# A change to a kernel

A Trainium2 kernel in raw Bass. Each change is traced through the code before it is run; then its result is given, and at the end why.

## The inputs

From the reference program:

~~~python
D_MODEL = 1024
BATCH = 1
SEQ = 512
DEPTH = 2
DEC_BATCH = 8
DEC_SEQ = 8
PAST_LEN = 256
PAGE_SIZE = 128
HEAD_DIM = 64
CONV_K = 4
RMS_EPS = 1e-6
MLP_HIDDEN = 4 * D_MODEL
QUERY_BLOCK = 128
N_AB = (DEPTH + 1) // 2
N_CD = DEPTH // 2
SSM_HEADS = D_MODEL // 64
SSM_HEAD_DIM = 64
SSM_INNER = SSM_HEADS * SSM_HEAD_DIM
SSM_GROUPS = 2
SSM_STATE = 128
SSM_CONV_DIM = SSM_INNER + 2 * SSM_GROUPS * SSM_STATE
SSM_CHUNK = 128
NSA_HEADS = D_MODEL // 64
NSA_KV_HEADS = 2
NSA_REP = NSA_HEADS // NSA_KV_HEADS
NSA_BLOCK = 64
NSA_TOPK = 16
NSA_WINDOW = 512
NSA_CMP_HIDDEN = 256
GDN_HEADS = D_MODEL // 128
GDN_HEAD_DIM = 128
GDN_WIDTH = GDN_HEADS * GDN_HEAD_DIM
GDN_CHUNK = 64
DIL_PATTERNS = ((128, 1), (512, 4), (2048, 16))
DIL_GROUPS = len(DIL_PATTERNS)
DIL_HEADS_PER_GROUP = 8
AB_IN = SSM_INNER + SSM_CONV_DIM + SSM_HEADS + NSA_HEADS * HEAD_DIM + 6 * NSA_KV_HEADS * HEAD_DIM + 3 * NSA_HEADS
AB_MIX = SSM_INNER + NSA_HEADS * HEAD_DIM
NEG = -1e30
~~~

The reference program's inputs, by name, type and shape:

~~~text
x_prompt: float32 [1, 512, 1024]
x_sample: float32 [8, 8, 1024]
cache_ssm_conv: float32 [1, 8, 3, 1536]
state_ssm: float32 [1, 8, 16, 64, 128]
cache_nsa_kv: float32 [1, 20, 128, 4, 2, 64]
cache_nsa_win_kv: float32 [1, 8, 256, 2, 2, 64]
cache_gdn_conv: float32 [1, 8, 3, 3072]
state_gdn: float32 [1, 8, 8, 128, 128]
cache_dil0_kv: float32 [1, 8, 128, 2, 8, 64]
cache_dil1_kv: float32 [1, 8, 256, 2, 8, 64]
cache_dil2_kv: float32 [1, 8, 256, 2, 8, 64]
page_table: int32 [8, 2]
norm_mix_pre: float32 [2, 1024]
norm_mix_post: float32 [2, 1024]
norm_mlp_pre: float32 [2, 1024]
norm_mlp_post: float32 [2, 1024]
mlp_w1: float32 [2, 1024, 4096]
mlp_w2: float32 [2, 4096, 1024]
ab_w_in: float32 [1, 1024, 4416]
ab_w_out: float32 [1, 2048, 1024]
ssm_conv_w: float32 [1, 4, 1536]
ssm_conv_b: float32 [1, 1536]
ssm_dt_bias: float32 [1, 16]
ssm_a_log: float32 [1, 16]
ssm_d: float32 [1, 16]
ssm_norm_w: float32 [1, 1024]
nsa_pe_k: float32 [1, 64, 64]
nsa_pe_v: float32 [1, 64, 64]
nsa_ck_w1: float32 [1, 4096, 256]
nsa_ck_w2: float32 [1, 256, 64]
nsa_cv_w1: float32 [1, 4096, 256]
nsa_cv_w2: float32 [1, 256, 64]
cd_w_in: float32 [1, 1024, 8720]
cd_w_out: float32 [1, 1536, 1024]
gdn_conv_w: float32 [1, 4, 3072]
gdn_dt_bias: float32 [1, 8]
gdn_a_log: float32 [1, 8]
gdn_norm_w: float32 [1, 128]
~~~

## The kernel

This version passes the check below. Parts that the changes do not touch are left out, as marked.

~~~python
from contextlib import ExitStack, contextmanager
import numpy as np
import concourse.bass as bass
from concourse import mybir
F32 = mybir.dt.float32
F32R = mybir.dt.float32r
I32 = mybir.dt.int32
ALU = mybir.AluOpType
ACT = mybir.ActivationFunctionType
AX = mybir.AxisListType
P = 128
D = 1024
KT = D // P
SEQ = 512
NB, NS = 8, 8
TS = NB * NS
NT = SEQ // P
TT = NT + 1
TOK = SEQ + TS
HALF = TOK // 2
TP = TT * P
# ... lines 22 to 34 left out
GH = 8
GW = 1024
DH = 8
DW = DH * HD
# ... lines 39 to 47 left out
WIDE = 512
# ... lines 49 to 51 left out
Z_BANKS = (0, 1, 4, 5, 2, 3, 6, 7)
DG = 3
LATE_Q = 4
TILES = [(t, P if t < NT else TS) for t in range(TT)]
# ... lines 56 to 59 left out
        self.eng, self.sem, self.n = eng, sem, 0
# ... lines 61 to 75 left out
def stage(nc, *names):
    at = nc.next_id()
    sems = [nc.alloc_semaphore(f"{name}_{at}") for name in names]
    clear_spent(nc)
    with nc.Block() as block:
        yield (block, *sems)
    SPENT.extend(sems)
def bc(ap, axis, n):
    u = ap.unsqueeze(axis)
    shape = list(u.shape)
    shape[axis] = n
# ... lines 87 to 94 left out
    K.at = {}
# ... lines 96 to 162 left out
    K.chunks = plan
    K.end, K.split_at, K.split_chunks = [], [], []
    done = 0
    for n, (_, _, units, split, _) in enumerate(plan):
# ... lines 167 to 171 left out
    K.hi_sent = K.lo_sent = 0
# ... lines 173 to 176 left out
    K.high_slot, K.high_free, held = [], [], {}
# ... lines 178 to 189 left out
def fill_ring(K, sp, last):
    while K.issued <= min(last, len(K.chunks) - 1):
# ... lines 192 to 194 left out
        kt, cols, _, _, parts = K.chunks[n]
        W = slot(K.WR, n, RING, kt, cols)
# ... lines 197 to 199 left out
def chunk_wait(K, pe, n):
    kt, cols = K.chunks[n][:2]
    pe.wait_ge(K.w_landed[n % RING], landed(K, n))
    return slot(K.WR, n, RING, kt, cols)
def split_high(K, act, last):
    while K.hi_sent < len(K.split_chunks) and K.split_chunks[K.hi_sent] <= last:
        i = K.hi_sent
        n = K.split_chunks[i]
        used = K.chunks[n][0] * K.chunks[n][1]
        act.wait_ge(K.w_landed[n % RING], landed(K, n))
        if K.high_free[i] is not None:
            act.wait_ge(K.mm, K.end[K.high_free[i]])
        act.copy(high_slot(K, i, used), K.WR[:, n % RING, 0:used]).then_inc(K.hi, 1)
        K.hi_sent += 1
def split_low(K, pool, last):
    while K.lo_sent < len(K.split_chunks) and K.split_chunks[K.lo_sent] <= last:
# ... lines 216 to 218 left out
        pool.wait_ge(K.hi, i + 1)
        pool.tensor_tensor(K.WRr[:, n % RING, 0:used], K.WR[:, n % RING, 0:used],
                           high_slot(K, i, used).bitcast(F32), ALU.subtract).then_inc(K.lo, 1)
        K.lo_sent += 1
def split_wait(K, pe, n):
    kt, cols = K.chunks[n][:2]
    i = K.split_at[n]
    pe.wait_ge(K.lo, i + 1)
    return high_slot(K, i, kt * cols).rearrange("p (k n) -> p k n", k=kt), slot(K.WRr, n, RING, kt, cols)
# ... lines 228 to 234 left out
def first_norm(nc, K, HW, rowp):
    XS = K.YT[:, 0:KT, :].rearrange("p k n -> p (k n)").rearrange("p (t d) -> p t d", t=TT)
    table = K.table
    with ExitStack() as ctx:
        SQ = ctx.enter_context(nc.sbuf_tensor("fn_sq", [P, 2, TOK], F32))
# ... lines 240 to 248 stand in the diff
            def _(sp):
                sp.wait_ge(K.table_in, 16)
                for b in range(NB):
                    for n in range(PAGES):
# ... lines 253 to 258 left out
            def _(pe):
# ... lines 260 to 263 left out
                for k in range(KT):
                    if k >= 3:
                        x_copied(pe, k - 3)
                    for t, n in TILES:
# ... lines 268 to 276 left out
                for k in range(KT):
                    pe.wait_ge(hi_done, k + 1)
                    pe.wait_ge(lo_done, k + 1)
# ... lines 280 to 288 left out
            def _(act):
                for i, r in enumerate((K.ssm_a_log, K.ssm_dt_bias, K.ssm_d)):
                    act.dma_start(rowp[:, i, :], r[0].partition_broadcast(P)).then_inc(heads_in, 16)
                for k in range(KT):
                    if k % 2:
                        act.wait_ge(turned, k + 1)
                        act.copy(K.XT[:, k, 0:TOK], K.PSF[:, (k % 3) * 1024:(k % 3) * 1024 + TOK]).then_inc(x_act, 1)
# ... lines 296 to 299 left out
                split_high(K, act, K.at["sconv"])
# ... lines 301 to 304 left out
                for k in range(KT):
                    act.wait_ge(h_done, k + 1)
                    act.copy(K.HH[:, k, 0:TOK], K.HT[:, k, 0:TOK]).then_inc(hi_done, 1)
                act.wait_ge(heads_in, 48)
                act.activation(rowp[:, 0, :], rowp[:, 0, :], ACT.Exp)
            @block.vector
            def _(dve):
# ... lines 312 to 323 left out
                            dve.wait_ge(added, k - 1)
                            dve.tensor_tensor(SS[:], SS[:], SQ[:, (k - 1) % 2, :], ALU.add).then_inc(added, 1)
                dve.wait_ge(rs_done, 1)
# ... lines 327 to 333 stand in the diff
                                                 ALU.mult, ALU.mult).then_inc(h_done, 1)
                    if k >= 1:
                        dve.wait_ge(hi_done, k)
                        dve.tensor_tensor(K.HTr[:, k - 1, 0:TOK], K.HT[:, k - 1, 0:TOK], K.HH[:, k - 1, 0:TOK].bitcast(F32),
# ... lines 338 to 349 stand in the diff
        for a, b in ((ah, bh), (ah, bl), (al, bh)):
            last = pe.matmul(out, a, b, start=(n == 0), stop=(n == 3 * len(terms) - 1))
            n += 1
    return last
def proj_matmuls(K, pe, W, at, pair):
    wh, wl = W
    c = slice(at * P, (at + 1) * P)
    for b in range(2):
        x = slice(b * HALF, (b + 1) * HALF)
        last = split_products(pe, K.PS[:, 2 * pair + b, 0:HALF],
                              [((wh[:, k, c], wl[:, k, c]), (K.HH[:, k, x], K.HTr[:, k, x])) for k in range(KT)])
    return last
def wide_matmuls(K, pe, W, t, bank, half, ks=range(KT // 2)):
    wh, wl = W
    rows, n = TILES[t][1], wh.shape[2]
    x = slice(t * P, t * P + rows)
# ... lines 366 to 375 stand in the diff
    for u in units:
        for e in done_by:
            done_by[e].append(done_by[e][-1] + (u[3] == e))
# ... lines 379 to 384 left out
    first = K.end[units[0][0] - 1]
    with stage(nc, f"{name}_act", f"{name}_dve") as (block, act_done, dve_done):
        sem = {"act": act_done, "dve": dve_done}
# ... lines 388 to 398 left out
        def _(pe):
            held = {}
            for i, (chunk, mode, at, eng, _) in enumerate(units):
                if i < wide_ahead:
                    continue
# ... lines 404 to 406 left out
                if 2 * i <= ahead or i == wide_ahead or units[i - 1][0] != chunk:
                    W = split_wait(K, pe, chunk)
                banks = (2 * place[i], 2 * place[i] + 1) if mode == "T" else (place[i],)
                if mode != 1:
                    for b in banks:
                        if b in held:
                            e, n = held[b]
                            pe.wait_ge(sem[e], n)
# ... lines 415 to 446 left out
def initialise(nc, K):
    with ExitStack() as ctx:
        def tmp(name, shape, dt=I32):
            return ctx.enter_context(nc.sbuf_tensor(name, shape, dt))
# ... lines 451 to 519 left out
        self.rows, self.groups = rows, groups
# ... lines 521 to 551 left out
class LevelMasks:
    def __init__(self, nc, ctx):
        self.diff, self.xr, self.fi, self.pi, self.t1, self.t2, self.lo = (
            ctx.enter_context(nc.sbuf_tensor(f"l_{n}", [P, P], I32)) for n in ("diff", "xr", "fi", "pi", "t1", "t2", "lo"))
# ... lines 556 to 570 left out
class DilatedMasks:
    def __init__(self, nc, ctx):
        def tmp(name, shape):
            return ctx.enter_context(nc.sbuf_tensor(f"j_{name}", shape, I32))
        self.diff, self.t1, self.t2 = (tmp(n, [P, P]) for n in ("diff", "t1", "t2"))
        self.step, self.half = tmp("step", [P, 1]), tmp("half", [P, 1])
# ... lines 577 to 623 left out
    for to, at, n in cols:
# ... lines 625 to 630 left out
        last = pe.transpose(K.PS[:, bank, c * n:(c + 1) * n], rows[0:n, c * P:(c + 1) * P], K.ident[0:n, 0:n])
    return last
def half_projection(K, pe, W, at, pair, b):
    wh, wl = W
# ... lines 635 to 637 left out
def project_conv(nc, K, name, first, n_ch, HW, bias, SX, keep, work, state, qk=None, decays=None, ahead=0):
# ... lines 639 to 644 left out
    before = K.end[first - 1] if first else 0
# ... lines 646 to 648 left out
    rows, out_p, out_s, cols = state
# ... lines 650 to 653 left out
    with stage(nc, f"{name}_raw", f"{name}_kept", f"{name}_tap", f"{name}_conv",
# ... lines 655 to 677 left out
        def _(pe):
# ... lines 679 to 683 left out
            for u in range(ahead // 2, n_ch + n_more):
                if u % 2 == 0 or 2 * u <= ahead:
                    W = split_wait(K, pe, first + u // 2)
# ... lines 687 to 831 left out
        last = pe.transpose(K.PS[0:27, 5 + c // 4, (c % 4) * P:(c % 4 + 1) * P], keep[:, c, :], K.ident[:])
    return last
def store_conv_state(K, sp, rows, out_p, out_s, cols):
    for to, at, n in cols:
# ... lines 836 to 838 left out
def units_ahead(K, pe, W, halves, pair=None):
    for at, b in halves:
        last = half_projection(K, pe, W, at, at if pair is None else pair, b)
        if b:
            last.then_inc(K.mm, 1)
def half_width_products(K, pe, W, n, bank):
    wh, wl = W
    for b in range(2):
        last = split_products(pe, K.PS[0:n, bank + b, 0:HALF],
                              [((wh[:, k, :], wl[:, k, :]), (K.HH[:, k, half_of(b)], K.HTr[:, k, half_of(b)])) for k in range(KT)])
# ... lines 849 to 886 left out
def ssd_tiles(nc, K, SX, Y, dt, la, dlast, acs, eacs, rowp, h0a):
    with ExitStack() as ctx:
        def sb(name, shape):
            return ctx.enter_context(nc.sbuf_tensor(name, shape, F32))
# ... lines 891 to 1118 left out
def ssd_sample(nc, K, Y, la, eacs, xdw, Btok, H, tmp, h0T, CTm, low, h0, request_state, chunk):
    HP = SH // 2
    GROUPS = 4
    with ExitStack() as ctx:
# ... lines 1123 to 1127 left out
        with stage(nc, "lax_ready", "bm_ready", "turned", "t_copied", "yoff_done", "cd_mm", "cd_ready", "s_mm", "s_read",
# ... lines 1129 to 1145 left out
            def _(pe):
                def turn(b):
# ... lines 1148 to 1198 left out
                W = split_wait(K, pe, chunk)
                for t in range(Z_AHEAD):
                    wide_matmuls(K, pe, W, t, Z_BANKS[t], 0).then_inc(K.mm, 1)
# ... lines 1202 to 1234 left out
                    for b in (2 * i, 2 * i + 1):
                        sp.dma_start(request_state(K.o_ssm_s, b), h0[b]).then_inc(K.state_out, 16)
                K.n_state_out += NB + 1
def ssm_gate(nc, K, Y, chunk):
# ... lines 1239 to 1248 stand in the diff
                sp.wait_ge(K.state_out, 16 * K.n_state_out)
            @block.gpsimd
            def _(pool):
                masks.draw(pool)
                split_low(K, pool, chunk + 4)
            @block.tensor
            def _(pe):
# ... lines 1256 to 1285 stand in the diff
def ssm_norm(nc, K, Y, chunk):
    with ExitStack() as ctx:
        SQ = ctx.enter_context(nc.sbuf_tensor("n_sq", [P, D], F32))
        ss = ctx.enter_context(nc.sbuf_tensor("n_ss", [P, TT], F32))
        nw = ctx.enter_context(nc.sbuf_tensor("n_w", [P, KT], F32))
        with stage(nc, "sq_done", "rs_link", "rs_done", "h_ready", "t_done", "yt_copied", "nw_in") as (
# ... lines 1292 to 1299 left out
            def _(act):
# ... lines 1301 to 1307 left out
                split_high(K, act, chunk + 1)
# ... lines 1309 to 1322 left out
            def _(pe):
                W = split_wait(K, pe, chunk)
                for u in range(KV_AHEAD - 1):
                    wide_matmuls(K, pe, W, u, KV_AHEAD + u, 0).then_inc(K.mm, 1)
                for t in range(TT):
# ... lines 1328 to 1334 left out
                    if t < KT // 2:
                        last = wide_matmuls(K, pe, W, KV_AHEAD - 1, 2 * KV_AHEAD - 1, 0, (t,))
# ... lines 1337 to 1339 left out
def nsa(nc, K):
    with ExitStack() as ctx:
        def sb(name, shape):
            return ctx.enter_context(nc.sbuf_tensor(name, shape, F32))
        QT = sb("a_QT", [P, REP, TOK])
        KV = sb("a_KV", [P, TT, 768])
# ... lines 1346 to 1352 left out
        def q_out(c):
            def evac(eng, pair, at):
                return copy_on(eng, in_halves(QT[:, 2 * c + at, :]), both_halves(K, pair))
            return evac
        def kv_out(c):
# ... lines 1358 to 1363 stand in the diff
                return eng.activation(GT[0:n, t, :], K.PS[0:n, bank, 768 - c0:width], ACT.Sigmoid)
            return evac
        units = []
# ... lines 1367 to 1373 stand in the diff
        def block_rows(sp, kv, g, at, src):
            sp.dma_start(rows[kv][g * RG + at:g * RG + at + src.shape[0]].rearrange("p (s d) -> p s d", d=HD), src)\
              .then_inc(K.rows_in, 16)
        def sync(sp, act_done, dve_done, done_by):
# ... lines 1378 to 1388 left out
            sp.dma_start(K.o_nsa_kv_p[0, 0].rearrange("(t p) k g d -> p t (k g d)", p=P), KV[:, 0:NT, 0:512]).then_inc(K.state_out, 16)
            sp.dma_start(K.o_nsa_kv_s[0].rearrange("b s k g d -> (b s) (k g d)"), KV[0:TS, NT, 0:512]).then_inc(K.state_out, 16)
            sp.dma_start(K.o_nsa_win_p[0, 0].rearrange("(t p) k g d -> p t (k g d)", p=P), KV[:, 0:NT, 512:768]).then_inc(K.state_out, 16)
            for b in range(NB):
                sp.dma_start(K.o_nsa_win_s[0, b, PAST - NS:].rearrange("s k g d -> s (k g d)"),
                             KV[b * NS:(b + 1) * NS, NT, 512:768]).then_inc(K.state_out, 16)
# ... lines 1395 to 1410 left out
def nsa_compress(nc, K, chunk, rows, pe_rows, w2, QT, KV, KTT, KCT, VC, VCZ, PCT, GT):
# ... lines 1412 to 1425 left out
    with stage(nc, "pe_turned", "k_turned", "k_copied", "turned", "t_copied", "hid_silu", "hid_turned", "hid_copied", "out_mm",
# ... lines 1427 to 1442 left out
        def _(pe):
# ... lines 1444 to 1452 left out
            def products(kv, c):
                W = chunk_wait(K, pe, chunk + 4 * kv + c)
# ... lines 1455 to 1560 left out
    rows = K.HF[:].rearrange("p k n -> p (k n)")[:, 1024 * b:1024 * (b + 1)] if b < 5 else \
# ... lines 1562 to 1568 left out
def nsa_prompt(nc, K, QT, KV, KTT, VCZ, PCT, GT, VC, GS):
    units = [(m, i, j) for m in range(REP) for i in range(NT) for j in range(2)]
    N = len(units)
    with ExitStack() as ctx:
        def sb(name, shape):
            return ctx.enter_context(nc.sbuf_tensor(name, shape, F32))
# ... lines 1575 to 1579 left out
        with stage(nc, "s_mm", "nm_ready", "exp_done", "r_ready", "p_even", "p_odd", "turned", "t_act", "t_dve", "pv_done",
# ... lines 1581 to 1616 left out
            def _(pe):
# ... lines 1618 to 1626 left out
                def turn(u):
# ... lines 1628 to 1737 left out
def nsa_sample(nc, K, KV, KTT, KCT, GS):
# ... lines 1739 to 1742 left out
    with ExitStack() as ctx:
        def sb(name, shape):
            return ctx.enter_context(nc.sbuf_tensor(name, shape, F32))
# ... lines 1746 to 1755 left out
        with stage(nc, "k_turned", "k_copied", "c_mm", "c_ready", "c_exp", "s_mm", "nm_ready", "exp_done", "p_ready",
# ... lines 1757 to 1763 left out
            def _(pe):
# ... lines 1765 to 1777 left out
                def scores(b):
# ... lines 1779 to 1782 left out
                    for j, (new, old) in enumerate(((0, NS), (PAST, 0))):
                        bank = 2 + 2 * (b % 2) + j
# ... lines 1785 to 1801 left out
                def turn(b):
# ... lines 1803 to 1896 left out
class Norms:
    def __init__(self, nc, ctx, name, M, post, pre, bank):
        self.M, self.post, self.pre, self.bank = M, post, pre, bank
        (self.sq1, self.ss1, self.ones, self.link, self.rs, self.scaled, self.x_new, self.sq2, self.ss2, self.h,
         self.hh, self.hl) = (ctx.enter_context(nc.semaphore(f"{name}_{s}")) for s in (
# ... lines 1902 to 1923 left out
def chain_x(K, dve, C, b, ks, n=None):
# ... lines 1925 to 1941 left out
def chain_add(K, pool, C, b, ks=range(1, KT)):
# ... lines 1943 to 1967 left out
def half_product(K, pe, out, wh, wl, c, b, C=None):
# ... lines 1969 to 1977 left out
def first_pair(K, pe, outs, wh, wl, C):
# ... lines 1979 to 1985 left out
    for j, out in enumerate(outs):
        c = slice(j * P, (j + 1) * P)
        for k in range(KT):
            pe.wait_ge(C.hl, k + 1)
            last = pe.matmul(out, wh[:, k, c], K.HTr[:, k, x], start=False, stop=(k == KT - 1))
        last.then_inc(K.mm, 1)
def layer_tail(nc, K, layer, parts):
# ... lines 1993 to 1996 left out
    before = K.end[mix - 1]
# ... lines 1998 to 2004 left out
    final_mm = K.end[up0 + 2 * order.index((False, LAST - 1))]
    def up_at(r, j):
        first = K.end[up0 + 2 * order.index((True, r)) - 1]
        return first + (4 + j if r == 0 else j) + 1
    def down_at(r, o):
        return K.end[up0 + 2 * order.index((False, r)) - 1] + o + 1
    with ExitStack() as ctx:
        def sb(name, shape, dt=F32):
            return ctx.enter_context(nc.sbuf_tensor(f"lt{layer}_{name}", shape, dt))
# ... lines 2014 to 2016 left out
        K.WX = sb("WX", [P, 2, KT * CW], F32R)
        AH, ACC = high_low("AH", [P, NA, TOK])
        SQ1 = sb("SQ1", [P, 2, 2, HALF])
        K.SS1, K.SS2 = sb("SS1", [P, 2, HALF]), sb("SS2", [P, 2, HALF])
        K.SQ2 = sb("SQ2", [P, 4, HALF])
        A = Norms(nc, ctx, f"mid{layer}", K.HT, 4 + 2 * layer, 2 * layer + 1, 6)
        Z = Norms(nc, ctx, f"end{layer}", ACC, 5 + 2 * layer, 2, 0)
        def hidden(r, j):
            o = 8 * (r % 2) + j
            return K.YTr[:, o, 0:TOK], K.YTr[:, o + 4, 0:TOK]
# ... lines 2027 to 2035 stand in the diff
            YO = K.HT[:].rearrange("p k n -> p (k n)").rearrange("p (t d) -> p t d", t=TT)
            @block.sync
            def _(sp):
# ... lines 2039 to 2041 left out
                if layer == 0:
                    sp.wait_ge(Z.x_new, 2 * KT)
                    sp.dma_start(K.x_mid, K.XT[:, :, 0:TOK]).then_inc(K.x_in, 16)
                    fill_ring(K, sp, gz + 3 + RING)
                else:
                    for t, n in TILES:
                        sp.wait_ge(y_act, t + 1)
                        sp.wait_ge(y_dve, t + 1)
# ... lines 2050 to 2053 left out
            def _(pe):
                def mix_product(o, b, c, W, first):
                    k0, kt = sum(parts[:c]), parts[c]
                    wh, wl = W
                    col, x = slice((o % 2) * P, (o % 2 + 1) * P), half_of(b)
                    for k in range(kt):
# ... lines 2060 to 2062 left out
                        for m, (w, y) in enumerate(((wh, AH), (wh, K.YTr), (wl, AH))):
# ... lines 2064 to 2067 left out
                for q in range(3):
                    for c in range(NC):
                        W = split_wait(K, pe, mix + q * NC + c)
# ... lines 2071 to 2079 left out
                for b in range(2):
                    for c in range(NC):
                        W = split_wait(K, pe, mix + 3 * NC + c)
# ... lines 2083 to 2093 left out
                for j, b in up_halves[2:]:
                    if b:
                        pe.wait_ge(relu_done, j + 1)
                    wh, wl = split_wait(K, pe, up0 + j // 2)
# ... lines 2098 to 2101 left out
                def up(r):
                    for half in range(2):
                        wh, wl = split_wait(K, pe, up0 + 2 * order.index((True, r)) + half)
# ... lines 2105 to 2115 left out
                def down(r):
                    pe.wait_ge(high_done, 4 * (r + 1))
                    pe.wait_ge(low_done, 4 * (r + 1))
                    for half in range(1 if r == LAST - 1 else 2):
                        wh, wl = split_wait(K, pe, up0 + 2 * order.index((False, r)) + half)
# ... lines 2121 to 2142 left out
                if layer == 0:
# ... lines 2144 to 2147 left out
                    for i, (j, b) in enumerate(z_halves):
# ... lines 2149 to 2154 left out
                        wh, wl = split_wait(K, pe, gz + j // 2)
# ... lines 2156 to 2159 left out
                    for j in (6, 7):
                        if j == 6:
                            wh, wl = split_wait(K, pe, gz + 3)
# ... lines 2163 to 2179 left out
            def _(act):
# ... lines 2181 to 2248 left out
                def square_acc(i):
                    o, b = i % KT, i // KT
                    act.wait_ge(acc_done, final_acc + final.index((LAST, o, b)) + 1)
                    if i >= 4:
                        act.wait_ge(Z.ss1, i - 3)
                    act.activation(SQ1[:, (i % 4) // 2, i % 2, :], ACC[:, o, half_of(b)], ACT.Square).then_inc(Z.sq1, 1)
# ... lines 2255 to 2257 left out
                if layer == 0:
                    chain_square(K, act, Z, 0, (0, 1))
                    for i in range(KT):
                        square_acc(KT + i)
                        if i + 2 < KT:
                            chain_square(K, act, Z, 0, (i + 2,))
                        if i == 4:
                            split_high(K, act, gz)
                    split_high(K, act, gz + 1)
                    chain_rms_both(K, act, Z)
                    chain_high(K, act, Z, 0)
                    split_high(K, act, gz + 2)
                    chain_square(K, act, Z, 1, range(8))
                    chain_rms(K, act, Z, 1, 4)
                    chain_high(K, act, Z, 1)
                    for i, (j, b) in enumerate(z_halves):
                        act.wait_ge(K.mm, z_first + i + 1)
                        act.activation(K.YT[:, j, half_of(b)], K.PS[:, z_banks[i], 0:HALF], ACT.Silu).then_inc(z_out, 1)
                        if i == 8:
                            split_high(K, act, gz + 3)
                    split_high(K, act, gz + 4)
                    for j in (6, 7):
                        act.wait_ge(K.mm, z_first + j + 7)
                        b = 4 + 2 * (j % 2)
                        act.activation(in_halves(K.YT[:, j, 0:TOK]), K.PS[:, b:b + 2, 0:HALF], ACT.Silu).then_inc(z_out, 1)
                else:
                    for i in range(KT):
                        square_acc(KT + i)
                    chain_rms(K, act, Z, 1, 2)
                    for t, n in TILES:
                        act.wait_ge(turned, t + 1)
                        o = 2048 + (t % 2) * D
# ... lines 2290 to 2299 stand in the diff
                    if b == 0:
                        split_low(K, pool, up0 + 1)
                    chain_low(K, pool, A, b)
                if layer == 0:
                    split_low(K, pool, gz - 1)
                    chain_add(K, pool, Z, 0)
                    split_low(K, pool, gz + 1)
                    chain_low(K, pool, Z, 0)
# ... lines 2308 to 2313 stand in the diff
            def _(dve):
                for k in range(NA):
                    dve.wait_ge(a_high, k + 1)
# ... lines 2317 to 2343 left out
                for i, (up, r) in enumerate(order):
                    if up:
                        for j in range(4):
# ... lines 2347 to 2351 left out
                            dve.tensor_copy(hi, x).then_inc(high_done, 1)
# ... lines 2353 to 2409 left out
def gdn(nc, K):
    with ExitStack() as ctx:
        def sb(name, shape):
            return ctx.enter_context(nc.sbuf_tensor(name, shape, F32))
# ... lines 2414 to 2417 left out
        rows = K.X[:, 0:1536]
        gdn_scalars(nc, K, K.at["ba"], C, HW)
        high = K.YT[:, 8:16, :].rearrange("p k n -> p (k n)")
        K.QE = nc.alloc_sbuf_tensor_at("g_QE", [P, 2, 2, TOK], F32, offset=Q_HOME)
        HH = GH // 2
# ... lines 2423 to 2441 left out
def gdn_scalars(nc, K, chunk, C, HW):
    U = TT * GH
    with ExitStack() as ctx:
        def sb(name, shape):
            return ctx.enter_context(nc.sbuf_tensor(name, shape, F32))
# ... lines 2447 to 2451 left out
        rows = [K.X[:, 1536 * p:1536 * (p + 1)] for p in range(2)]
        n_rows = NB * (CONVK - 1) + CONVK
        gf, gcf, dlf, bef, betaf = (x[:].rearrange("p t h -> p (t h)") for x in (C.g, C.gcum, C.dl, C.beg, C.beta))
        turned, cum, total = K.PS[:, 4, 0:2 * U], K.PS[:, 5, 0:U], K.PS[:, 5, U:2 * U]
        with stage(nc, "rows_in", "conv_in", "conv_turned", "padded", "ba_out", "ba_turned", "exp_in", "exp_out", "g_ready", "cum_mm",
# ... lines 2457 to 2489 left out
            def _(pe):
# ... lines 2491 to 2496 left out
                W = split_wait(K, pe, chunk + 1)
# ... lines 2498 to 2533 left out
def gdn_norm(nc, K, C, SX, high, N, h0, chunk):
# ... lines 2535 to 2537 left out
    with stage(nc, "squared", "summed", "logged", "rs_ready", "gated", "used") as (
# ... lines 2539 to 2547 left out
        def _(pe):
            W = split_wait(K, pe, chunk)
# ... lines 2550 to 2575 left out
LEVELS = 7
Q_HOME = 220128
def gdn_pair(nc, K, C, SX, bigs, S, pair, h_base, chunk):
# ... lines 2579 to 2585 left out
        b.XS, b.AL, b.TM, b.E, b.DT, b.LT, b.QKD, b.TT = tiles
# ... lines 2587 to 2596 left out
        b.bank = 4 * a
# ... lines 2598 to 2604 left out
    KS = range(1, LEVELS)
# ... lines 2606 to 2616 left out
    with stage(nc, "pe_0", "pe_1", "act_0", "act_1", "dve_0", "dve_1", "pool_0", "pool_1", "s0_in", "dve_link") as (
# ... lines 2618 to 2756 left out
        def _(pe):
# ... lines 2758 to 2764 left out
            def turn(out, src, n=TT):
# ... lines 2766 to 2828 left out
            for a, b in enumerate(B):
# ... lines 2830 to 2834 left out
                pe.matmul(out[:, 1, :], b.vb[0:TS, SEQ:TP], b.TT[0:TS, SEQ:TOK], start=False, stop=True,
                          skip_group_check=True).then_inc(pes[a], 1)
            for a, b in enumerate(B):
                pe.wait_ge(acts[a], AC["VT"])
                pe.wait_ge(dves[a], DV[("S", NT - 1)])
                pe.transpose(K.PS[0:TS, b.bank + 1, 0:P], b.TM[:, SEQ:TOK], K.ident[:]).then_inc(pes[a], 1)
            for a, b in enumerate(B):
                pe.wait_ge(acts[a], AC["VN4"])
                pe.matmul(K.PS[:, b.bank + 3, 256:256 + TS], b.VN4, b.QKD[0:TS, SEQ:TOK], start=False, stop=True,
                          skip_group_check=True).then_inc(pes[a], 1)
# ... lines 2845 to 2851 left out
NEW = DG * TS
def dilated(nc, K):
    HP = DH // 2
    with ExitStack() as ctx:
        def sb(name, shape):
            return ctx.enter_context(nc.sbuf_tensor(name, shape, F32))
        K.MS = sb("MS", [P, OLD])
        K.HM = sb("HM", [P, 2])
        q_tiles = [K.XT[:, i, 0:TOK] for i in range(2 * HP)] + [K.YT[:, 12 + i, 0:TOK] for i in range(HP)]
        def q_out(c):
            def evac(eng, pair, at):
                return copy_on(eng, in_halves(q_tiles[2 * c + at]), both_halves(K, pair))
            return evac
        chunk = K.at["dilq"] + LATE_Q - 2 * DG
# ... lines 2866 to 2868 left out
        KD = sb("d_K", [P, DG * HP, TOK])
        V = sb("d_V", [P, TT, DG * DW])
        spare = sb("d_spare", [P, 2048])
        KST = spare[:].rearrange("p (s n) -> p s n", s=4)
        dilated_keys(nc, K, chunk + 2 * DG, KD, KST)
# ... lines 2874 to 2891 stand in the diff
                w = min(DIL_W[g], SEQ)
                at = t * P - (SEQ - w)
                o = K.o_dil_p[g][0, 0, :, 0].rearrange("s h d -> s (h d)")
                stores.append([(o[at:at + P], 0, P)] if at >= 0 else [])
# ... lines 2896 to 2911 stand in the diff
            split_low(K, pool, chunk + 2 * DG)
        @block.tensor
# ... lines 2914 to 2920 stand in the diff
                    last = pe.transpose(K.PS[:, 6 + i % 2, h * P:h * P + n], KS[0:n, i % 4, h * P:(h + 1) * P], K.ident[0:n, 0:n])
# ... lines 2922 to 2963 stand in the diff
    N = len(units)
    work = K.HT[:].rearrange("p k n -> p (k n)")
    SE = [ap.rearrange("p (e n) -> p e n", e=2) for ap in (work[:, 0:2560], work[:, 2560:5120],
# ... lines 2967 to 2969 left out
    with ExitStack() as ctx:
# ... lines 2971 to 2976 left out
        with stage(nc, "s_near", "s_mm", "nm_ready", "exp_done", "p_ready", "turned", "t_out", "pv_done", "y_out",
                   "dve_link") as (block, s_near, s_mm, nm_ready, exp_done, p_ready, turned, t_out, pv_done, y_out, dve_link):
            @block.sync
            def _(sp):
                for c in range(DG):
                    w, cc = min(DIL_W[c], SEQ), slice(c * DW, (c + 1) * DW)
                    t0 = (SEQ - w) // P
                    sp.dma_start(K.o_dil_p[c][0, 0, :, 1].rearrange("(t p) h d -> p t (h d)", p=P), V[:, t0:NT, cc])\
                      .then_inc(K.state_out, 16)
                    w = min(DIL_W[c], PAST)
                    for b in range(NB):
                        sp.dma_start(K.o_dil_s[c][0, b, w - NS:, 1].rearrange("s h d -> s (h d)"),
                                     V[b * NS:(b + 1) * NS, NT, cc]).then_inc(K.state_out, 16)
                K.n_state_out += DG * (1 + NB)
                load_old(K, sp, old_keys(K, V, 0), 0, 0, K.old_keys[0])
                sp.wait_ge(K.state_out, 16 * K.n_state_out)
            @block.tensor
            def _(pe):
                def scores(u):
                    hp, i = units[u]
                    lo, hi = max(0, i - 1) * P, (i + 1) * P
# ... lines 2998 to 3002 left out
                    product(0, 0, K.PS[:, 4, 0:hi - lo], lo).then_inc(s_near, 1)
# ... lines 3004 to 3008 left out
                def turn(t):
# ... lines 3010 to 3019 left out
                def values(t):
# ... lines 3021 to 3025 left out
                    for n, (g, k) in enumerate(ks):
                        for e in range(2):
                            v = g * DW + (2 * hp + e) * HD
                            last = pe.matmul(K.PS[e * HD:(e + 1) * HD, 7, i * P:(i + 1) * P], V[:, k, v:v + HD],
                                             PT[:, t % 4, e, n, :], start=(c + n == 0), stop=(c + n == len(keys(i)) - 1),
                                             skip_group_check=True)
# ... lines 3032 to 3042 left out
            def _(act):
# ... lines 3044 to 3055 left out
                for s in range(N + 2):
                    ladder = range(first_turn[s - 2], first_turn[s - 1]) if s >= 2 else range(0)
                    half = len(ladder) // 2
# ... lines 3059 to 3067 left out
            def _(dve):
                do = Chain(dve, dve_link)
                def front(u, e):
                    i = units[u][1]
                    lo, hi = max(0, i - 1) * P, (i + 1) * P
# ... lines 3073 to 3111 left out
def dilated_sample(nc, K, q_tiles, KD, V, spare):
# ... lines 3113 to 3121 left out
    with ExitStack() as ctx:
        mx = ctx.enter_context(nc.sbuf_tensor("v_mx", [P, 2], F32))
        sm = ctx.enter_context(nc.sbuf_tensor("v_sm", [P, 2], F32))
        with stage(nc, "k_turned", "k_copied", "q_ready", "s_mm", "nm_ready", "exp_done", "p_ready", "turned", "t_copied", "tn_copied",
# ... lines 3126 to 3141 left out
            def _(pe):
# ... lines 3143 to 3166 left out
                def turn(b):
# ... lines 3168 to 3289 left out
def build(nc, K, upto=99):
    SPENT.clear()
    with ExitStack() as ctx:
        def sb(name, shape, dt=F32):
            return ctx.enter_context(nc.sbuf_tensor(name, shape, dt))
        def sem(name):
            return ctx.enter_context(nc.semaphore(name))
        K.n_phys = K.nsa_kv.shape[1]
        K.PS = ctx.enter_context(nc.psum_tensor("PS", [P, 8, 512], F32))
        K.PSF = K.PS[:].rearrange("p b n -> p (b n)")
# ... lines 3300 to 3302 left out
        K.X = sb("X", [P, KT * TP])
        K.XT = K.X[:].rearrange("p (k n) -> p k n", k=KT)
        K.HF, K.HH = sb2("HH", [P, KT, TP])
        K.HT, K.HTr = sb2("HT", [P, KT, TP])
        K.YT, K.YTr = sb2("YT", [P, 16, TP])
        K.WR, K.WRr = sb2("WR", [P, RING, KT * CW])
        K.WH = sb("WH", [P, HIGHS, KT * CW], F32R)
        K.eps = sb("eps", [P, 1])
        K.normT = sb("normT", [P, 8, KT])
        K.ident, K.ones, K.B8, K.CM = (sb(n, [P, P]) for n in ("ident", "ones", "B8", "CM"))
        UN = sb("UN", [P, 2 * TT * P])
        K.U5, K.NM5 = (UN[:, i * TT * P:(i + 1) * TT * P].rearrange("p (t n) -> p t n", t=TT) for i in range(2))
        K.MJ = UN[:]
        K.CV, K.CN = sb("CV", [P, NT, NBLK]), sb("CN", [P, NT, NBLK])
        K.R8, K.SELH = sb("R8", [8, P]), sb("SELH", [P, NH])
        K.SELC, K.SELT = sb("SELC", [P, NB, TS]), sb("SELT", [P, NB])
        K.MO = sb("MO", [P, 3, 15, NS])
        K.w_landed = [sem(f"w_landed{i}") for i in range(RING)]
# ... lines 3321 to 3327 stand in the diff
        K.rows_in, K.mlp_in, K.gates_in = sem("rows_in"), sem("nsa_mlp_in"), sem("gates_in")
        K.old_keys, K.old_values = ([sem(f"old_{n}{i}") for i in range(3)] for n in ("keys", "values"))
        K.n_state_out, K.n_keys_out = 0, [0] * 4
        K.issued = 0
        plan_chunks(K)
        K.x_mid = nc.dram_tensor("x_mid", (P, KT, TOK), F32).ap()
        K.table = sb("table", [1, NB * PAGES], I32)
        K.table_in = sem("table_in")
        YTF = K.YT[:].rearrange("p k n -> p (k n)")
        K.conv_rows, K.norm_rows = YTF[:, KT * TP:KT * TP + SCONV], YTF[0:8 * KT, KT * TP + SCONV:KT * TP + SCONV + P]
# ... lines 3338 to 3350 left out
        with stage(nc, "y_done") as (block, y_done):
            @block.sync
            def _(sp):
# ... lines 3354 to 3356 left out
                for i in range(4):
                    sp.wait_ge(K.keys_out[i], 16 * K.n_keys_out[i])
# ... lines 3359 to 3386 left out
    for name, shape in _OUTS:
        o[name] = nc.dram_tensor(f"out_{name}", shape, F32, kind="ExternalOutput").ap()
    K = Ctx()
# ... lines 3390 to 3393 left out
     K.gdn_dt_bias, K.gdn_a_log, K.gdn_norm_w) = (i[n] for n in _INS)
    K.dil = (d0, d1, d2)
# ... lines 3396 to 3398 left out
    K.o_dil_p, K.o_dil_s = (p0, p1, p2), (s0, s1, s2)
    K.past = nc.dram_tensor("past_rows", (NB, PAST, 4 * 2 * HD), F32).ap()
    K.gate_rows = nc.dram_tensor("gate_rows", (TS, 3 * NH), F32).ap()
# ... lines 3402 to 3404 left out
~~~

## The check

Each version is built for the chip and then run in the instruction-level simulator with its race detector on. The run must end, and the outputs must be finite and agree with the reference within bounds. A version can fail by a data race, a semaphore race, a deadlock, NaN or inf, wrong values, a read of memory that it has not written, or a refusal by the build. The simulator fills memory that was never written with NaN and refuses most reads of bytes that still belong to an earlier tile.

## Change 1, to the kernel above

~~~diff
--- before.py
+++ after.py
@@ -240,9 +240,9 @@
         SS = ctx.enter_context(nc.sbuf_tensor("fn_ss", [P, TOK], F32))
         RS = ctx.enter_context(nc.sbuf_tensor("fn_rs", [P, TOK], F32))
         with stage(nc, "small_turned", "small_out", "turned", "x_dve", "x_act", "sq_done", "added", "summed", "rs_link", "rs_done",
-                   "h_done", "hi_done", "lo_done", "heads_in", "padded") as (
+                   "h_done", "hi_done", "lo_done", "heads_in") as (
                 block, small_turned, small_out, turned, x_dve, x_act, sq_done, added, summed, rs_link, rs_done,
-                h_done, hi_done, lo_done, heads_in, padded):
+                h_done, hi_done, lo_done, heads_in):
             def x_copied(eng, k):
                 eng.wait_ge(x_act if k % 2 else x_dve, k // 2 + 1)
             @block.sync
@@ -327,7 +327,6 @@
                 dve.wait_ge(small_out, 1)
                 dve.wait_ge(x_dve, KT // 2)
                 dve.wait_ge(x_act, KT // 2)
-                dve.wait_ge(padded, 3)
                 for k in range(KT + 1):
                     if k < KT:
                         dve.scalar_tensor_tensor(K.HT[:, k, 0:TOK], K.XT[:, k, 0:TOK], K.normT[:, 0, k:k + 1], RS[:],
@@ -338,12 +337,9 @@
                                           ALU.subtract).then_inc(lo_done, 1)
             @block.gpsimd
             def _(pool):
-                pool.memset(K.HT[:, :, TOK:TP], 0.0).then_inc(padded, 1)
-                pool.wait_ge(padded, 1)
-                pool.tensor_copy(K.HH[:, :, TOK:TP], K.HT[:, :, TOK:TP]).then_inc(padded, 1)
-                pool.wait_ge(padded, 2)
-                pool.tensor_copy(K.HTr[:, :, TOK:TP], K.HT[:, :, TOK:TP]).then_inc(padded, 1)
                 split_low(K, pool, K.at["sconv"])
+                pool.wait_ge(lo_done, KT)
+                pool.tensor_copy(K.HH[:, :, TOK:TP], K.HT[:, :, SEQ:TOK])
 def split_products(pe, out, terms):
     n = 0
     for (ah, al), (bh, bl) in terms:
@@ -366,10 +362,20 @@
     kt = KT // 2
     for k in ks:
         h, l = K.HH[:, kt * half + k, x], K.HTr[:, kt * half + k, x]
-        for m, (a, w) in enumerate(((h, wh), (h, wl), (l, wh))):
-            last = pe.matmul(K.PS[0:rows, bank, 0:n], a, w[:, k, :], start=(half == 0 and k == 0 and m == 0),
-                             stop=(half == 1 and k == kt - 1 and m == 2), skip_group_check=True)
+        terms = ((h, wh), (h, wl), (l, wh))
+        if folded(t, n):
+            terms = ((K.HH[:, kt * half + k, SEQ:TP], wh), (h, wl))
+        for m, (a, w) in enumerate(terms):
+            last = pe.matmul(K.PS[0:a.shape[1], bank, 0:n], a, w[:, k, :], start=(half == 0 and k == 0 and m == 0),
+                             stop=(half == 1 and k == kt - 1 and m == len(terms) - 1), skip_group_check=True)
     return last
+def folded(t, n):
+    return t == NT and n == WIDE
+def fold(dve, K, out, bank):
+    dve.tensor_copy(out, K.PS[TS:P, bank, :]).then_inc(K.upper_out, 1)
+    K.n_upper_out += 1
+    dve.wait_ge(K.upper_out, K.n_upper_out)
+    return dve.tensor_tensor(out, out, K.PS[0:TS, bank, :], ALU.add)
 def project(nc, K, name, units, masks=None, sync=None, early=(), ahead=0, wide_ahead=0):
     done_by = {"act": [0], "dve": [0]}
     place, n_wide, n_pairs = [], 0, 0
@@ -1239,10 +1245,11 @@
     with ExitStack() as ctx:
         SZ = ctx.enter_context(nc.sbuf_tensor("g_SZ", [P, 2, WIDE], F32))
         masks = SampleMasks(nc, ctx, 3, ((0, 1),))
-        units = [(c, t) for c in range(2) for t in range(TT)]
+        turn = (NT, *range(NT))
+        units = [(c, t) for c in range(2) for t in turn]
         def product_at(c, t):
-            return K.end[chunk + 2 * c] + t + 1
-        with stage(nc, "z_silu", "z_used") as (block, z_silu, z_used):
+            return K.end[chunk + 2 * c] + turn.index(t) + 1
+        with stage(nc, "z_sum", "z_silu", "z_used") as (block, z_sum, z_silu, z_used):
             @block.sync
             def _(sp):
                 fill_ring(K, sp, chunk + 3 + RING)
@@ -1256,30 +1263,39 @@
                 for c in range(2):
                     for half in range(2):
                         W = split_wait(K, pe, chunk + 2 * c + half)
-                        for t in range(TT):
+                        for t in turn if half else range(TT):
                             i = TT * c + t
                             if half == 0 and i < Z_AHEAD:
                                 continue
                             if half == 0 and i >= 8:
-                                pe.wait_ge(z_silu, i - 7)
+                                pe.wait_ge(z_silu, i - 6)
                             wide_matmuls(K, pe, W, t, Z_BANKS[i % 8], half).then_inc(K.mm, 1)
             @block.scalar
             def _(act):
                 for i, (c, t) in enumerate(units):
+                    if t == NT:
+                        split_high(K, act, chunk + 2 * c + 1)
                     if t == 0:
-                        split_high(K, act, chunk + 2 * c + 1)
-                    if t == 1:
                         split_high(K, act, chunk + 2 * c + 2)
-                    act.wait_ge(K.mm, product_at(c, t))
+                    if t == NT:
+                        act.wait_ge(z_sum, c + 1)
+                    else:
+                        act.wait_ge(K.mm, product_at(c, t))
                     if i >= 2:
                         act.wait_ge(z_used, i - 1)
                     n = TILES[t][1]
-                    act.activation(SZ[0:n, i % 2, :], K.PS[0:n, Z_BANKS[i % 8], :], ACT.Silu).then_inc(z_silu, 1)
+                    z = SZ[0:n, i % 2, :]
+                    act.activation(z, z if t == NT else K.PS[:, Z_BANKS[(TT * c + t) % 8], :], ACT.Silu).then_inc(z_silu, 1)
             @block.vector
             def _(dve):
                 masks.build(K, dve)
                 for i, (c, t) in enumerate(units):
                     n = TILES[t][1]
+                    if t == NT:
+                        dve.wait_ge(K.mm, product_at(c, t))
+                        if i >= 2:
+                            dve.wait_ge(z_used, i - 1)
+                        fold(dve, K, SZ[0:n, i % 2, :], Z_BANKS[(TT * c + t) % 8]).then_inc(z_sum, 1)
                     y = Y[0:n, t, c * WIDE:(c + 1) * WIDE]
                     dve.wait_ge(z_silu, i + 1)
                     dve.tensor_tensor(y, y, SZ[0:n, i % 2, :], ALU.mult).then_inc(z_used, 1)
@@ -1358,6 +1374,8 @@
             c0, width = KV_COLS[c]
             def evac(eng, bank, t):
                 n = TILES[t][1]
+                if folded(t, width):
+                    return fold(eng, K, KV[0:n, t, 0:width], bank)
                 if c == 0:
                     return copy_on(eng, KV[0:n, t, 0:width], K.PS[0:n, bank, 0:width])
                 eng.copy(KV[0:n, t, c0:768], K.PS[0:n, bank, 0:768 - c0])
@@ -1367,7 +1385,7 @@
         chunk = K.at["nsa"]
         for c in range(2):
             units += [(chunk + 2 * c, 0, t, None, None) for t in range(TT)]
-            units += [(chunk + 2 * c + 1, 1, t, "act" if c else ("act", "dve")[t % 2], kv_out(c)) for t in range(TT)]
+            units += [(chunk + 2 * c + 1, 1, t, "act" if c else ("dve", "act")[t % 2], kv_out(c)) for t in (NT, *range(NT))]
         for c in range(4):
             for m in range(2):
                 units.append((chunk + 4 + c, "T", m, ("act", "dve")[m], q_out(c)))
@@ -2027,9 +2045,9 @@
         def whole(r, j):
             return K.YT[:, 8 * (r % 2) + j + 4, 0:TOK]
         with stage(nc, "a_high", "a_low", "x_back", "relu_done", "sq_done", "high_done", "low_done", "acc_done", "z_out",
-                   "turned", "y_act", "y_dve", "padded") as (
+                   "turned", "y_act", "y_dve") as (
                 block, a_high, a_low, x_back, relu_done, sq_done, high_done, low_done, acc_done, z_out,
-                turned, y_act, y_dve, padded):
+                turned, y_act, y_dve):
             gz = K.at["gz"]
             z_first = K.end[gz - 1]
             z_banks = (4, 5, 6, 7, 2, 3) * 2
@@ -2290,10 +2308,6 @@
                         act.copy(YO[0:n, t, 0:512], K.PSF[0:n, o:o + 512]).then_inc(y_act, 1)
             @block.gpsimd
             def _(pool):
-                pool.memset(K.HT[:, :, TOK:TP], 0.0).then_inc(padded, 1)
-                pool.wait_ge(padded, 1)
-                pool.tensor_copy(K.HTr[:, :, TOK:TP], K.HT[:, :, TOK:TP]).then_inc(padded, 1)
-                pool.wait_ge(padded, 2)
                 split_low(K, pool, up0)
                 for b in range(2):
                     chain_add(K, pool, A, b)
@@ -2308,6 +2322,8 @@
                     split_low(K, pool, gz + 2)
                     chain_low(K, pool, Z, 1)
                     split_low(K, pool, gz + 4)
+                    pool.wait_ge(Z.hl, 2 * KT)
+                    pool.tensor_copy(K.HH[:, :, TOK:TP], K.HT[:, :, SEQ:TOK])
                 else:
                     split_low(K, pool, up0 + 2 * len(order) - 1)
             @block.vector
@@ -2874,18 +2890,26 @@
         def v_out(c):
             def evac(eng, bank, t):
                 n = TILES[t][1]
+                if folded(t, WIDE):
+                    return fold(eng, K, V[0:n, t, c * WIDE:(c + 1) * WIDE], bank)
                 return copy_on(eng, V[0:n, t, c * WIDE:(c + 1) * WIDE], K.PS[0:n, bank, :])
             return evac
         units = []
         for c in range(DG):
             units += [(chunk + 4 * DG + 2 * c, 0, t, None, None) for t in range(TT)]
-            units += [(chunk + 4 * DG + 2 * c + 1, 1, t, ("act", "dve")[t % 2], v_out(c)) for t in range(TT)]
+            units += [(chunk + 4 * DG + 2 * c + 1, 1, t, ("dve", "act")[t % 2], v_out(c)) for t in (NT, *range(NT))]
         project(nc, K, "dilv", units)
         dilated_prompt_heads(nc, K, q_tiles, KD, V, spare)
         dilated_sample(nc, K, q_tiles, KD, V, spare)
 def dilated_keys(nc, K, chunk, KD, KS):
-    units = [(g, t) for g in range(DG) for t in range(TT)]
-    with stage(nc, "k_rows", "turned", "k_copied") as (block, k_rows, turned, k_copied):
+    units = [(g, t) for g in range(DG) for t in (NT, *range(NT))]
+    def rows_in(eng, i):
+        g, t = units[i]
+        if t == NT:
+            eng.wait_ge(k_sums, g + 1)
+        else:
+            eng.wait_ge(k_rows, NT * g + t + 1)
+    with stage(nc, "k_rows", "k_sums", "turned", "k_copied") as (block, k_rows, k_sums, turned, k_copied):
         stores = []
         for g, t in units:
             if t < NT:
@@ -2896,16 +2920,20 @@
             else:
                 w = min(DIL_W[g], PAST)
                 stores.append([(K.o_dil_s[g][0, b, w - NS:, 0].rearrange("s h d -> s (h d)"), b * NS, NS) for b in range(NB)])
+        def row_free(eng, i):
+            if i >= 4:
+                eng.wait_ge(turned, i - 3)
+                eng.wait_ge(K.keys_out[i % 4], 16 * sum(len(stores[j]) for j in range(i % 4, i, 4)))
         @block.sync
         def _(sp):
             for i, (g, t) in enumerate(units):
-                if t == 0:
+                if t == NT:
                     fill_ring(K, sp, chunk + 2 * g + RING)
-                sp.wait_ge(k_rows, i + 1)
+                rows_in(sp, i)
                 for dst, p0, n in stores[i]:
                     sp.dma_start(dst, KS[p0:p0 + n, i % 4, :]).then_inc(K.keys_out[i % 4], 16)
                     K.n_keys_out[i % 4] += 1
-                if t == 1:
+                if t == 0:
                     fill_ring(K, sp, chunk + 2 * g + 1 + RING)
         @block.gpsimd
         def _(pool):
@@ -2914,7 +2942,7 @@
         def _(pe):
             def turn(i):
                 n = TILES[units[i][1]][1]
-                pe.wait_ge(k_rows, i + 1)
+                rows_in(pe, i)
                 if i >= 2:
                     pe.wait_ge(k_copied, i - 1)
                 for h in range(4):
@@ -2922,42 +2950,46 @@
                 last.then_inc(turned, 1)
             for g in range(DG):
                 W = split_wait(K, pe, chunk + 2 * g)
-                for t in range(TT):
-                    i = TT * g + t
+                for j in range(TT):
+                    i = TT * g + j
                     if i >= 6:
-                        pe.wait_ge(k_rows, i - 5)
-                    wide_matmuls(K, pe, W, t, i % 6, 0).then_inc(K.mm, 1)
-                    if t == 0 and g:
+                        rows_in(pe, i - 6)
+                    wide_matmuls(K, pe, W, units[i][1], i % 6, 0).then_inc(K.mm, 1)
+                    if j == 0 and g:
                         turn(i - 1)
                 W = split_wait(K, pe, chunk + 2 * g + 1)
-                for t in range(TT):
-                    i = TT * g + t
-                    wide_matmuls(K, pe, W, t, i % 6, 1).then_inc(K.mm, 1)
-                    if t:
+                for j in range(TT):
+                    i = TT * g + j
+                    wide_matmuls(K, pe, W, units[i][1], i % 6, 1).then_inc(K.mm, 1)
+                    if j:
                         turn(i - 1)
             turn(len(units) - 1)
         @block.scalar
         def _(act):
-            sent = [0] * 4
             for i, (g, t) in enumerate(units):
+                if t == NT:
+                    split_high(K, act, chunk + 2 * g + 1)
+                    continue
                 if t == 0:
-                    split_high(K, act, chunk + 2 * g + 1)
-                if t == 1:
                     split_high(K, act, chunk + 2 * g + 2)
-                act.wait_ge(K.mm, K.end[chunk + 2 * g] + t + 1)
-                if i >= 4:
-                    act.wait_ge(turned, i - 3)
-                    act.wait_ge(K.keys_out[i % 4], 16 * sent[i % 4])
-                n = TILES[t][1]
-                act.copy(KS[0:n, i % 4, :], K.PS[0:n, i % 6, :]).then_inc(k_rows, 1)
-                sent[i % 4] += len(stores[i])
+                act.wait_ge(K.mm, K.end[chunk + 2 * g] + i % TT + 1)
+                row_free(act, i)
+                act.copy(KS[:, i % 4, :], K.PS[:, i % 6, :]).then_inc(k_rows, 1)
         @block.vector
         def _(dve):
+            def sums(i):
+                g, t = units[i]
+                dve.wait_ge(K.mm, K.end[chunk + 2 * g] + 1)
+                row_free(dve, i)
+                fold(dve, K, KS[0:TS, i % 4, :], i % 6).then_inc(k_sums, 1)
+            sums(0)
             for i, (g, t) in enumerate(units):
                 n = TILES[t][1]
                 dve.wait_ge(turned, i + 1)
                 dve.tensor_copy(KD[:, 4 * g:4 * g + 4, t * P:t * P + n],
                                 K.PS[:, 6 + i % 2, :].rearrange("p (h n) -> p h n", h=4)[:, :, 0:n]).then_inc(k_copied, 1)
+                if i + 1 < len(units) and units[i + 1][1] == NT:
+                    sums(i + 1)
 def dilated_prompt_heads(nc, K, q_tiles, KD, V, spare):
     HP = DH // 2
     units = [(hp, i) for hp in range(HP) for i in range(NT)]
@@ -3321,7 +3353,8 @@
         K.x_in, K.small_in, K.past_in, K.kept, K.state_out, K.weights_in = (
             sem(n) for n in ("x_in", "small_in", "past_in", "kept", "state_out", "weights_in"))
         K.n_weights_in = 0
-        K.mm, K.hi, K.lo = (sem(n) for n in ("mm", "hi", "lo"))
+        K.mm, K.hi, K.lo, K.upper_out = (sem(n) for n in ("mm", "hi", "lo", "upper_out"))
+        K.n_upper_out = 0
         K.keys_out = [sem(f"keys_out{i}") for i in range(4)]
         K.request_in = sem("request_in")
         K.h0_in = [sem(f"h0_in{i}") for i in range(2)]
~~~

### Trace

1. Hunks, in order.
- first_norm stage: semaphore `padded` removed.
- first_norm DVE: `dve.wait_ge(padded, 3)` removed.
- first_norm Pool: pad memset and two copies removed; after `lo_done >= 8`, `HH[:, :, 576:640]` is written from `HT[:, :, 512:576]`, with no increment.
- `wide_matmuls`: for t = 4 and n = 512, the terms become `HH[:, k, 512:640]` times `wh` (128 output partitions) and `h` times `wl` (64). New `fold` on DVE with semaphore `K.upper_out`.
- `ssm_gate`: order (4,0,1,2,3), new `z_sum`, wait `z_silu` i-6, banks by `(TT*c+t) % 8`.
- `nsa`: `kv_out` folds; second-half units reordered, engines swapped.
- `layer_tail`: `padded` and the Pool pad block removed; layer 0 copies the HH pad after `Z.hl >= 16`.
- `dilated`: `v_out` folds, units reordered.
- `dilated_keys`: reorder, `k_sums`, `rows_in`, `row_free`, `sums`.
- `build`: `K.upper_out`, `K.n_upper_out`.

2. Arithmetic of the fold. TOK = 576, TP = 640, TS = 64. `K.HT, K.HTr = sb2(...)`, and the subtract writes `K.HTr = HT - HH`, which reads as one buffer under two types, as `K.WR`/`K.WRr` in `split_low`; `sb2` itself is left out. After `lo_done` reaches 8, `HT[:, :, 512:576]` holds the low parts. Per k, partitions 0..63 receive h·wh + h·wl and partitions 64..127 receive l·wh. `fold` adds the halves, giving the old three terms. The first matmul has `start=True` over 128 partitions; the Trainium skill, "PSUM — Partial Sum Buffer", says this clears the bits on all written quadrants, so both ranges accumulate from a clean start. `stop` falls on a 64-partition matmul; that page says the last flag has no effect.

3. Legality in `fold`. `tensor_copy(out, K.PS[TS:P, bank, :])` reads PSUM from partition 64 and writes SBUF from partition 0, 64 partitions, both quadrant starts. The add has one SBUF and one PSUM input, both at partition 0. The read-after-write between them is closed by `dve.wait_ge(K.upper_out, K.n_upper_out)`; only DVE increments it. The Pool copy into float32r `HH` is the same form as the removed `pool.tensor_copy(K.HH...)`, SBUF only. In `nsa` and `dilv`, t = 4 gives `("dve", "act")[0]`, so `fold` runs on DVE, provided `KV_COLS[1]` is not 512 wide; the slice `768 - c0:width` with 48 gates gives 304.

4. Pool pad copies. In first_norm, `lo_done` gets 8 increments if the last subtract covers k - 1 = 7; the loop `range(KT + 1)` does. PE's waits `lo_done, k + 1` already reach 8. The copy writes columns 576..639, while ACT writes `HH[:, k, 0:TOK]`; disjoint. The first folded read is in `ssm_gate`, several blocks later, and the `ssd_sample` lookahead covers `t in range(Z_AHEAD)`. Were Z_AHEAD 5, it would still be a later block. In `layer_tail` the copy follows `Z.hl >= 2*KT`; the increments of `hl` are left out, though `pe.wait_ge(C.hl, k + 1)` shows one per k for a half, so 16 for two. Readers are in `dilated_keys` and the `dilv` projection, later blocks.

5. Does the HH pad survive? `K.HF` aliases `HH`; the printed reuse at line 1560 belongs to NSA attention, after the kv projection and before layer_tail rewrites the pad. Whether a left-out line reads `HT[:, :, 576:640]`, now not zeroed, is not printed. Printed readers use `0:TOK`, `HALF` slices or `rows = 64` for t = 4.

6. `ssm_gate` banks. `Z_BANKS = (0,1,4,5,2,3,6,7)`. c = 0 uses banks 0,1,4,5,2 for t = 0..4. c = 1 uses i = 5..9: 3,6,7,0,1. ACT units: u0 (0,4), u1 (0,0), u2 (0,1), up to u9. i = 8 reuses bank 0, read by u1, needing `z_silu >= 2`; the wait is 8 - 6 = 2. i = 9 reuses bank 1, read by u2, needing 3; the wait is 3. Closed by `pe.wait_ge(z_silu, i - 6)`.

7. `ssm_gate` counts and cycles. Second-half products are issued in `turn` order, so `turn.index(t) + 1` matches. DVE u0: `K.mm`, fold into `SZ[:,0]`, `z_sum` = 1, ACT Silu in place, `z_silu` = 1, multiply. u5: DVE waits `z_used >= 4` (u3 last used slot 1), folds bank 1 (`Z_BANKS[9 % 8]`), ACT waits `z_sum >= 2`. ACT's `split_high(chunk+1)` precedes its `z_sum` wait; `chunk+2` is split at u1, `chunk+3` at u5, after u4. PE's c = 1 first half needs only u0, u1 and u2. `chunk+4` at u6 waits `high_free`, a product count of an earlier chunk. DVE reads bank 2 or 1 while ACT is held at its `z_sum` wait, reading no bank. No cycle.

8. `project` with reordered units. First halves run t = 0..4, second halves 4,0,1,2,3. Is the second half placed in the bank of the first half with the same t? The loop filling `place` is left out, and the diff does not touch it. If it looks the bank up by `at`, the reorder is sound; if it subtracts TT from the index, tiles would mix. The printed lines do not decide this. `held` and `done_by` go by unit and engine, and `fold` returns its last instruction for the increment.

9. `dilated_keys` PE. Unit i has t = 4 at i = 0, 5, 10; bank i % 6 for both halves. i = 6 reuses bank 0: `rows_in(0)` gives `k_sums >= 1`. i = 7: `k_rows >= 1`. i = 10: unit 4, `k_rows >= 4`. i = 11: unit 5, `k_sums >= 2`. i = 14: unit 8 = (1,2), `k_rows >= 7`; ACT counts four per g, so it is the 7th. Correct.

10. DVE cycles. Order: sums(0), copies 0..4, sums(5), copies 5..9, sums(10). Copy 4 needs `turn(4)`, issued in g = 1 after unit 5's first half. sums(5) needs `K.end[chunk+2] + 1`, the first second-half product; before it PE waits for units 0..3 only. For g = 2, `rows_in(5)` at i = 11 needs sums(5), already reachable. `turn(i)` waits `k_copied >= i - 1`; turn(6) needs copy 4, turn(5) copy 3; both precede sums(5). ACT at i = 5 splits `chunk+3` after copy 4, whose product is in g = 0.

11. `KS` slots. `row_free(i)` waits `turned >= i - 3` and all earlier stores of slot i % 4. Stores: unit 0 has 8; g = 0, w = 128, only t = 3 (unit 4) has 1. i = 4: `keys_out[0] >= 128`. i = 5: slot 1, count 0. i = 8: 16·9 = 144. i = 9: unit 5's 8 stores, 128. No later store on that slot can be issued before the write it guards, so each wait is exact. The same sums as the old `sent`.

12. Weighing. The printed waits close every bank and slot reuse, and no cycle was found. The riskiest new access is the folded matmul reading `HH[:, :, 576:640]`, closed by `pool.wait_ge(lo_done, KT)` and `pool.wait_ge(Z.hl, 2 * KT)` plus the block boundaries. Open points lie in unprinted lines: `place` in `project` and readers of the unzeroed `HT` pad. The forecast is a pass.

Verdict before the run: it passes the check (chance of passing: 73 in 100).

### Result

The version read memory that it had not written, or went out of bounds.

~~~text
RuntimeError: Attempt to read data for sbuf tensor HT (id: 9) accessed memory that's potentially conflicting with
  - HTr_50 (line 3334, 
~~~

## Why change 1 failed

Another version passed the same check. Against the failing version:

~~~diff
--- before.py
+++ after.py
@@ -339,7 +339,7 @@
             def _(pool):
                 split_low(K, pool, K.at["sconv"])
                 pool.wait_ge(lo_done, KT)
-                pool.tensor_copy(K.HH[:, :, TOK:TP], K.HT[:, :, SEQ:TOK])
+                pool.tensor_copy(K.HH[:, :, TOK:TP], K.HTr[:, :, SEQ:TOK])
 def split_products(pe, out, terms):
     n = 0
     for (ah, al), (bh, bl) in terms:
@@ -2323,7 +2323,7 @@
                     chain_low(K, pool, Z, 1)
                     split_low(K, pool, gz + 4)
                     pool.wait_ge(Z.hl, 2 * KT)
-                    pool.tensor_copy(K.HH[:, :, TOK:TP], K.HT[:, :, SEQ:TOK])
+                    pool.tensor_copy(K.HH[:, :, TOK:TP], K.HTr[:, :, SEQ:TOK])
                 else:
                     split_low(K, pool, up0 + 2 * len(order) - 1)
             @block.vector
~~~

The fault is the name under which the new Pool copy reads. In `first_norm` the DVE subtract writes the low parts through `K.HTr[:, k - 1, 0:TOK]`. After `pool.wait_ge(lo_done, KT)` has passed with all 8 increments, the last writer of columns 512..575 is therefore `HTr`. The added line `pool.tensor_copy(K.HH[:, :, TOK:TP], K.HT[:, :, SEQ:TOK])` reads those bytes as `HT`. The rule comes from the message: the simulator refuses a read through `HT` of bytes that belong to another tensor, here `HTr_50`. The message names both tensors but not the instruction; the `first_norm` copy is likely the one, as it runs before its twin in `layer_tail`.

In the passing kernel the printed `HT` reads were protected by order: the subtract reads `K.HT` after `scalar_tensor_tensor` wrote it as `HT`, and the removed copies read `HT[:, :, TOK:TP]` after a memset under the same name.

Both hunks of the repair read `K.HTr[:, :, SEQ:TOK]`, in `first_norm` the name that last wrote the bytes; in `layer_tail` this is likely so, but the writes of `chain_low` are left out. They change no wait and no column, so if the two names share one address, as the message implies, the data moved is likely the same and the repair corrects the ownership only. No run shown tests whether a Pool read of float32r-written bytes as float32 differs on the chip.

The trace in hindsight. Step 2 noticed the alias and let it go: "After `lo_done` reaches 8, `HT[:, :, 512:576]` holds the low parts." It assumed that bytes written as `HTr` may be read as `HT`. Step 4 then checked only the order and the columns of the copy, never who last wrote the source under the name `HT`. The printed subtract has `K.HTr` as its output, and before the change every printed matmul on `K.HH` takes the low parts from `K.HTr`; the check's description says that most reads of bytes that still belong to an earlier tile are refused. Step 3 called the copy "the same form as the removed" one, but that one read a pad just memset as `HT`. Step 12 named the folded matmul as the riskiest access and missed the copy's source. A slip in step 10: at i = 6..9 PE waits for units 0..3, and `turn(4)` also waits for unit 4. Step 5 also cites line 1560, where the printed reuse of `K.HF` is line 1561. No second fault was claimed.

To carry over. When a change adds a read of a buffer that has two typed names over the same bytes, such as `HT` and `HTr`, find the last write to those columns and check that it used the name the new read uses. A correct semaphore wait does not settle this.
